# A change to a kernel

A Trainium2 kernel in raw Bass. Each change is traced through the code before it is run; then its result is given, and at the end why.

## The inputs

From the reference program:

~~~python
D_MODEL = 2048
BATCH = 1
SEQ = 512
DEPTH = 1
MIX_WIDTH = D_MODEL
ATTN_WIDTH = MIX_WIDTH // 2
POOL_WIDTH = MIX_WIDTH - ATTN_WIDTH
HEAD_DIM = 64
N_ATTN_HEADS = ATTN_WIDTH // (2 * HEAD_DIM)
ROT_DIM = HEAD_DIM // 4
ROPE_THETA = 500000.0
POOL_WINDOWS = (2, 4, 8, 16)
N_POOL_GROUPS = len(POOL_WINDOWS)
POOL_GROUP = POOL_WIDTH // N_POOL_GROUPS
IN_WIDTH = 4 * ATTN_WIDTH + 2 * POOL_WIDTH
Q_BLOCK = 128
EPS = 1e-6
kernel_name = 'hybrid_diffattn_pool_block'
_drawn_inputs = setup_inputs
def setup_inputs(seed: int = 0) -> dict:
    key = jax.random.key(seed)
    ks = jax.random.split(key, 14)
    nrm = jax.random.normal
    f32 = jnp.float32
    x = nrm(ks[0], (BATCH, SEQ, D_MODEL), f32)
    norm_w = 1.0 + 0.02 * nrm(ks[1], (DEPTH, D_MODEL), f32)
    w_in = nrm(ks[2], (DEPTH, D_MODEL, IN_WIDTH), f32) * D_MODEL ** -0.5
    q_norm_w = 1.0 + 0.02 * nrm(ks[3], (DEPTH, HEAD_DIM), f32)
    k_norm_w = 1.0 + 0.02 * nrm(ks[4], (DEPTH, HEAD_DIM), f32)
    lambda_q1 = 0.1 * nrm(ks[5], (DEPTH, HEAD_DIM), f32)
    lambda_k1 = 0.1 * nrm(ks[6], (DEPTH, HEAD_DIM), f32)
    lambda_q2 = 0.1 * nrm(ks[7], (DEPTH, HEAD_DIM), f32)
    lambda_k2 = 0.1 * nrm(ks[8], (DEPTH, HEAD_DIM), f32)
    subln_w = 1.0 + 0.02 * nrm(ks[9], (DEPTH, 2 * HEAD_DIM), f32)
    w_pool = nrm(ks[10], (DEPTH, N_POOL_GROUPS, POOL_GROUP, POOL_GROUP), f32) * POOL_GROUP ** -0.5
    pool_scale = 1.0 + 0.02 * nrm(ks[11], (DEPTH, POOL_WIDTH), f32)
    w_out = nrm(ks[12], (DEPTH, MIX_WIDTH, D_MODEL), f32) * MIX_WIDTH ** -0.5
    return {'x': x, 'norm_w': norm_w, 'w_in': w_in, 'q_norm_w': q_norm_w, 'k_norm_w': k_norm_w,
            'lambda_q1': lambda_q1, 'lambda_k1': lambda_k1, 'lambda_q2': lambda_q2, 'lambda_k2': lambda_k2,
            'subln_w': subln_w, 'w_pool': w_pool, 'pool_scale': pool_scale, 'w_out': w_out}
def setup_inputs(seed=0):
    import zlib
    import numpy as np
    out = dict(_drawn_inputs(seed))
    spreads = {}
    factors = {'norm_w': 3.41,
     'q_norm_w': 7.305,
     'k_norm_w': 8.0,
     'lambda_q1': 8.0,
     'lambda_q2': 3.2,
     'lambda_k2': 4.922,
     'subln_w': 8.0,
     'pool_scale': 8.0}
    for name, (base, spread) in spreads.items():
        noise = np.random.default_rng([zlib.crc32(name.encode()), seed]).standard_normal(out[name].shape)
        drawn = base * np.exp(spread * noise) if base else spread * noise
        out[name] = __import__('jax').numpy.asarray(drawn.astype(out[name].dtype))
    for name, factor in factors.items():
        out[name] = (out[name] * factor).astype(out[name].dtype)
    return out
~~~

## The kernel

This version passes the check below. Parts that the changes do not touch are left out, as marked.

~~~python
import math
from contextlib import ExitStack
import concourse.bass as bass
from concourse import mybir
F32 = mybir.dt.float32
F32R = mybir.dt.float32r
U8 = mybir.dt.uint8
ALU = mybir.AluOpType
ACT = mybir.ActivationFunctionType
AX_X = mybir.AxisListType.X
P = 128
HEAD_DIM = 64
N_WINDOWS = 4
EPS = 1e-6
LAMBDA_INIT = 0.2
PAD = 8
RAW_SLOTS = 4
W_SLOTS = 4
def hybrid_block(nc, x, norm_w, w_in, q_norm_w, k_norm_w, lq1, lk1, lq2, lk2, subln_w, w_pool,
                 pool_scale, w_out, identity, pair_ones, rope_cos, rope_sin, inv_count, out):
    SEQ, D = x.shape
    KT = D // P
    ST = SEQ // P
    A = w_in.shape[1] // 6
    GC = 256
    ROUNDS = A // GC
    UNITS, HALVES = 24, 48
    G_UNITS, G_HALVES = 4, 8
    IN_HALVES = ROUNDS * HALVES
    NC = 512
    KP = KT // 2
    SH = SEQ // 2
    HN = D // 2
    PASSES = 7
    P_HALVES = 2 * KP
    START = 1
    ITEMS = 2 * ST
    SCALE = 1.0 / math.sqrt(HEAD_DIM)
    XW = SEQ + 2 * PAD
    K, Q, V, GA, U, GP = range(6)
    COLUMNS = (A, 0, 2 * A, 3 * A, 4 * A, 5 * A)
    with ExitStack() as ctx:
        def sb(name, shape, dt=F32):
            return ctx.enter_context(nc.sbuf_tensor(name, shape, dt))
        def sem(name):
            return ctx.enter_context(nc.semaphore(name))
        ARENA = (2 * KT + KT) * SEQ * 4 + RAW_SLOTS * 4096 + 2 * W_SLOTS * 2048 + 3 * 8192 + 2 * 4096 + 2 * 8192 + 21120
        at0 = -(-nc.sbuf_base // 64) * 64
        sb("arena", [P, at0 - nc.sbuf_base + ARENA], U8)
        place = [at0]
        def fixed(name, shape, dt=F32, at=None):
            offset = place[0] if at is None else at
            size = 4
            for n in shape[1:]:
                size *= n
            if at is None:
                place[0] += size
            return nc.alloc_sbuf_tensor_at(name, shape, dt, offset=offset), offset
# ... lines 59 to 74 left out
        tall, _ = fixed("tall", [P, KP, HN], at=q_stack_at)
# ... lines 76 to 107 left out
        x_rstd = sb("x_rstd", [P, ST])
        row_max = sb("row_max", [P, 2])
        neg_max = sb("neg_max", [P, 2])
        row_sum = sb("row_sum", [P, 2])
        row_inv = sb("row_inv", [P, 2])
        coef = sb("coef", [P, 1])
        ps = ctx.enter_context(nc.psum_tensor("ps", [P, 8, 512], F32))
        S0, TB, OB = 4, 6, 7
        OUT_BANKS = ((0, 1, TB, OB), (2, 3, S0, S0 + 1))
        PASS_SET = (0, 1, 0, 1, 0, 1, 0)
        PASS_FRESH = (True, True, False, False, True, True, False)
        PASS_WIDE = (True, True, False, True, False, False, True)
        PASS_LANDED = (16, 16, 16, 32, 16, 48, 48)
        x_rows = mixed[:, :].rearrange("p (t n) -> p t n", t=ST)
        mixed_t = mixed[:, :].rearrange("p (k n) -> p k n", k=KT)
        def block_of(row, col, pair):
            return mixed_t[:, col * KP + 2 * pair:col * KP + 2 * pair + 2, row * SH:(row + 1) * SH]
        def sum_of(pair):
            return form_sum[:, 2 * pair:2 * pair + 2, :]
        def form_fp32(p, pair):
            return (block_of(0, 0, pair), sum_of(pair), block_of(0, 1, pair), sum_of(pair),
                    block_of(1, 0, pair), sum_of(pair), block_of(1, 1, pair))[p]
        def form_pair(split, p, pair):
            at = (p % 2) * (KP // 2) + pair
            return split[:, at, :].rearrange("p (j s) -> p j s", j=2)
        def form_tile(split, p, j, i):
            at = (p % 2) * (KP // 2) + j // 2
            return split[:, at, (j % 2) * SH + i * P:(j % 2) * SH + (i + 1) * P]
        def w_tile(p, j):
            if not PASS_WIDE[p]:
                return tall[:, j, :]
            return raw[:, j, :] if j < RAW_SLOTS else wide_b[:, j - RAW_SLOTS, :]
        def x_part(row, col, b):
            return (x_left, x_right)[col][:, row, b % 2, (b // 2) * NC:(b // 2 + 1) * NC]
        def corner_part(b):
            return corner[:, b % 2, (b // 2) * NC:(b // 2 + 1) * NC]
        norm_row = work[:, 0:D]
        norm_source = work[0:1, D:2 * D]
        def wk(i):
            return work[:, i * 2 * XW:(i + 1) * 2 * XW].rearrange("p (c n) -> p c n", c=2)[:, :, PAD:PAD + SEQ]
        def wk_cols(i, a, b):
            return work[:, i * 2 * XW:(i + 1) * 2 * XW].rearrange("p (c n) -> p c n", c=2)[:, :, a:b]
        def twice(t):
            return t[:, :].unsqueeze(1).to_broadcast([P, 2, SEQ])
# ... lines 152 to 162 left out
        w_hi_ready, w_lo_ready, w_used = sem("w_hi_ready"), sem("w_lo_ready"), sem("w_used")
# ... lines 164 to 172 left out
        head_done, head_normed, head_mixed = sem("head_done"), sem("head_normed"), sem("head_mixed")
        wp_hi_ready, wp_lo_ready = sem("wp_hi_ready"), sem("wp_lo_ready")
        diff_ready, diff_hi_ready, diff_lo_ready = sem("diff_ready"), sem("diff_hi_ready"), sem("diff_lo_ready")
        pool_done, pool_mixed = sem("pool_done"), sem("pool_mixed")
        form_summed, form_hi_ready, form_lo_ready = sem("form_summed"), sem("form_hi_ready"), sem("form_lo_ready")
        wide_in = [sem(f"wide_in{j}") for j in range(KP)]
        tall_in = [sem(f"tall_in{j}") for j in range(KP)]
        wide_added = [sem(f"wide_added{j}") for j in range(KP)]
        tall_added = [sem(f"tall_added{j}") for j in range(KP)]
        x_part_in = [sem(f"x_part_in{i}") for i in range(4)]
        bank_done, first_copied, bank_read = sem("bank_done"), sem("first_copied"), sem("bank_read")
        x_summed, out_stored = sem("x_summed"), sem("out_stored")
# ... lines 185 to 187 left out
        out_tiles = out.rearrange("(t p) n -> p t n", p=P)
        def w_block(row, col, j):
            return w_out_rows[:, row * KP + j, col * HN:(col + 1) * HN]
        def x_block(tensor, row, col):
            return tensor[:, 2 * row:2 * row + 2, col * HN:(col + 1) * HN]
        def p_halves(p, j, part):
            return IN_HALVES + P_HALVES * p + 2 * j + part + 1
        def wait_bank(engine, p, b):
            if b % 2 == 0:
                engine.wait_ge(bank_done, 2 * p + b // 2 + 1)
            else:
                engine.wait_ge(w_used, p_halves(p, KP - 1, b // 2))
        block = ctx.enter_context(nc.Block())
        @block.sync
        def _(sp):
            for t in range(ST):
                sp.dma_start(x_rows[:, t, :], x_tiles[:, t, :]).then_inc(x_in[t], 16)
            def load_in(unit, rnd):
                g, j = divmod(unit, G_UNITS)
                sp.dma_start(raw[:, unit % RAW_SLOTS, :].rearrange("p (k n) -> p k n", k=4),
                             w_in_rows[:, 4 * j:4 * j + 4, bass.ds(rnd * GC + COLUMNS[g], GC)]
                             ).then_inc(raw_in[unit % RAW_SLOTS], 16)
            def load_wide(j):
                sp.dma_start(w_tile(0, j), w_block(0, 0, j)).then_inc(wide_in[j], 16)
            def load_tall(j, row, col):
                sp.dma_start(tall[:, j, :], w_block(row, col, j)).then_inc(tall_in[j], 16)
            def load_x(row, col):
                sp.dma_start((x_left, x_right)[col][:, row], x_block(x_tiles, row, col)
                             ).then_inc(x_part_in[2 * row + col], 16)
            def store(row, col, p):
                sp.wait_ge(bank_read, 4 * p)
                sp.dma_start(x_block(out_tiles, row, col), (x_left, x_right)[col][:, row]).then_inc(out_stored, 16)
            for unit in range(RAW_SLOTS):
                load_in(unit, 0)
            for dst, src in ((ones_pair[:, :], pair_ones), (cos_t[:, :], rope_cos),
                             (sin_t[:, :], rope_sin), (sw[:, :], subln_w),
                             (qw[0:64, :], q_norm_w), (qw[64:128, :], q_norm_w),
                             (kw[0:64, :], k_norm_w), (kw[64:128, :], k_norm_w)):
                sp.dma_start(dst, src).then_inc(const_in, 16)
            for n, src in enumerate((lq1, lq2, lk1, lk2)):
                sp.dma_start(lam_in[:, n, :], src.to_broadcast([P, HEAD_DIM])).then_inc(lam_loaded, 16)
            def swap_halves(unit, rnd):
                if unit == 11:
                    sp.wait_ge(q_low_ready, rnd * 2 + 2)
                    sp.dma_start(q_stack[64:128, 0].bitcast(F32), q_low[0:64].bitcast(F32)).then_inc(q_moved, 16)
                    sp.dma_start(q_stack[0:64, 1].bitcast(F32), q_low[64:128].bitcast(F32)).then_inc(q_moved, 16)
                if unit == 10:
                    sp.wait_ge(qk_hi_ready, rnd * 4 + 2)
                    sp.dma_start(kh_twice[64:128, 0].bitcast(F32), kh_twice[0:64, 0].bitcast(F32)).then_inc(k_moved, 16)
                    sp.dma_start(kh_twice[0:64, 1].bitcast(F32), kh_twice[64:128, 1].bitcast(F32)).then_inc(k_moved, 16)
                    sp.wait_ge(k_low_ready, rnd * 2 + 2)
                    sp.dma_start(kl_twice[64:128, 0].bitcast(F32), kl_twice[0:64, 0].bitcast(F32)).then_inc(k_moved, 16)
                    sp.dma_start(kl_twice[0:64, 1].bitcast(F32), kl_twice[64:128, 1].bitcast(F32)).then_inc(k_moved, 16)
            with sp.Fori(0, ROUNDS - 1) as r:
                for unit in range(UNITS):
                    sp.wait_ge(w_lo_ready, r * HALVES + 2 * unit + 2)
                    nxt = unit + RAW_SLOTS
                    if nxt < UNITS:
                        load_in(nxt, r)
                    else:
                        load_in(nxt - UNITS, r + 1)
                    swap_halves(unit, r)
            r = ROUNDS - 1
            for unit in range(UNITS):
                sp.wait_ge(w_lo_ready, r * HALVES + 2 * unit + 2)
                nxt = unit + RAW_SLOTS
                if nxt < UNITS:
                    load_in(nxt, r)
                else:
                    load_wide(nxt - UNITS)
                swap_halves(unit, r)
            sp.wait_ge(head_done, ROUNDS * 2)
            for j in range(RAW_SLOTS, KP):
                load_wide(j)
            sp.wait_ge(pool_done, ROUNDS)
            sp.wait_ge(w_used, IN_HALVES)
            for p in range(PASSES):
                for j in range(KP):
                    if p == 0 or p == 1:
                        if j % 2 == 1:
                            sp.wait_ge(w_lo_ready, p_halves(p, j, 1))
                            load_tall(4 * p + j // 2, 1, 0)
                        if j == 2:
                            load_x(1 - p, 0)
                        if p == 1 and j == 6:
                            load_x(1, 1)
                    if p == 2:
                        sp.wait_ge(w_lo_ready, p_halves(p, j, 1))
                        load_tall(j, 0, 1)
                    if p == 3 and j == 0:
                        load_x(0, 1)
                    if p == 3 and j == 2:
                        store(0, 0, 2)
                    if p == 4:
                        sp.wait_ge(w_lo_ready, p_halves(p, j, 1))
                        load_tall(j, 1, 1)
                    if p == 5 and j == 2:
                        store(1, 1, 4)
                    if p == 6 and j == 2:
                        store(0, 1, 5)
            for b in range(4):
                sp.wait_ge(bank_read, 4 * (PASSES - 2) + b + 1)
                i, part = b % 2, b // 2
                sp.dma_start(out_tiles[:, 2 + i, part * NC:(part + 1) * NC], x_part(1, 0, b)).then_inc(out_stored, 16)
            sp.wait_ge(out_stored, 16 * 7)
        @block.gpsimd
        def _(pool):
            pool.wait_ge(norm_row_in, 16)
            nc.gpsimd.partition_broadcast(norm_row, norm_source, P).then_inc(norm_spread, 1)
            def add_wide(p, j, row, col):
                pool.wait_ge(w_lo_ready, p_halves(p, j, 1))
                pool.dma_start(w_tile(0, j), w_block(row, col, j), accum_op=ALU.add).then_inc(wide_added[j], 16)
            for j in range(KP):
                add_wide(0, j, 0, 1)
                if j == 0:
                    pool.wait_ge(pool_mixed, ROUNDS * 2 + START)
                    pool.wait_ge(head_mixed, ROUNDS * 2 + START)
                if j % 2 == 0:
                    pair = j // 2
                    nc.gpsimd.tensor_tensor(sum_of(pair), block_of(1, 0, pair), block_of(1, 1, pair), ALU.subtract
                                            ).then_inc(form_summed, 1)
            for j in range(KP):
                add_wide(1, j, 1, 1)
            for pair in range(KP // 2):
                pool.wait_ge(form_lo_ready, KP // 2 + pair + 1)
                nc.gpsimd.tensor_tensor(sum_of(pair), block_of(0, 0, pair), sum_of(pair), ALU.subtract
                                        ).then_inc(form_summed, 1)
            for pair in range(KP // 2):
                nc.gpsimd.tensor_tensor(block_of(1, 0, pair), block_of(0, 0, pair), block_of(1, 0, pair), ALU.subtract
                                        ).then_inc(form_summed, 1)
            for j in range(KP):
                pool.wait_ge(tall_in[j], 32)
                pool.dma_start(tall[:, j, :], w_block(1, 1, j), accum_op=ALU.add).then_inc(tall_added[j], 16)
            for pair in range(KP // 2):
                pool.wait_ge(form_lo_ready, 3 * (KP // 2) + pair + 1)
                nc.gpsimd.tensor_tensor(sum_of(pair), block_of(0, 1, pair), sum_of(pair), ALU.subtract
                                        ).then_inc(form_summed, 1)
            for j in range(KP):
                add_wide(3, j, 1, 0)
            for row, col in ((1, 1), (0, 1), (1, 0)):
                pool.wait_ge(x_part_in[2 * row + col], 16)
                if (row, col) == (1, 0):
                    pool.wait_ge(bank_read, 4)
                for b in range(4):
                    pool.wait_ge(bank_read, 8 + b + 1)
                    nc.gpsimd.tensor_tensor(x_part(row, col, b), x_part(row, col, b), corner_part(b),
                                            ALU.subtract if row > col else ALU.add).then_inc(x_summed, 1)
        @block.tensor
        def _(pe):
            for t in range(ST):
                pe.wait_ge(x_normed, t + 1)
                if t == 0:
                    pe.wait_ge(ident_in, 16)
                for b in range(2):
                    if t >= 2:
                        pe.wait_ge(h_lo_ready, 2 * (t - 2) + b + 1)
                    bank = 4 * (t % 2) + 2 * b
                    for i in range(8):
                        last = nc.tensor.transpose(ps[:, bank + i // 4, (i % 4) * P:(i % 4 + 1) * P],
                                                   x_rows[:, t, (8 * b + i) * P:(8 * b + i + 1) * P],
                                                   ident[:, :])
                    last.then_inc(x_transposed, 1)
            def products(dst, pairs, first, final):
                for i, (lhs, rhs) in enumerate(pairs):
                    last = nc.tensor.matmul(dst, lhs, rhs, start=first and i == 0,
                                            stop=final and i == len(pairs) - 1, skip_group_check=True)
                return last
            with pe.Fori(0, ROUNDS) as r:
                for m in range(HALVES):
# ... lines 357 to 372 left out
                    for kk in range(2):
                        k = 2 * hk + kk
                        for c in range(2):
                            wcol = slice(kk * GC + c * P, kk * GC + (c + 1) * P)
                            products(ps[:, bank + c, :],
                                     [(w_hi[:, slot, wcol], h_hi[:, k, :]), (w_hi[:, slot, wcol], h_lo[:, k, :])],
                                     k == 0, False)
                    pe.wait_ge(w_lo_ready, r * HALVES + m + 1)
                    for kk in range(2):
                        k = 2 * hk + kk
# ... lines 383 to 387 left out
                    if m in (9, 17):
                        n = int(m == 17)
                        pe.wait_ge(squares_low_ready, r * 4 + n + 1)
                        if n == 0:
                            pe.wait_ge(pool_mixed, r * 2 + START)
                        else:
                            pe.wait_ge(qk_normed, r * 2 + 1)
# ... lines 395 to 445 left out
                    if m in (41, 45):
# ... lines 447 to 450 left out
                        products(ps[:, TB if h else S0, :], [(ones_all_r[:, :], hsq_hi), (ones_all_r[:, :], hsq_lo)],
                                 True, True).then_inc(squares_summed, 1)
                    if m == 47:
                        pe.wait_ge(diff_lo_ready, r + 1 + START)
# ... lines 455 to 462 left out
                                                k == 0, k == 1)
                        last.then_inc(pool_done, 1)
            pe.wait_ge(evacuated, ROUNDS * 4 - 1 + START)
            pe.wait_ge(rstd_ready, ROUNDS * 4 + START)
            pe.wait_ge(head_normed, ROUNDS * 2 + START)
            for h in range(PASSES * P_HALVES):
                p, hj = divmod(h, P_HALVES)
                j, part = divmod(hj, 2)
                slot = h % W_SLOTS
                if hj == 0 and p == 1:
                    pe.wait_ge(evacuated, ROUNDS * 4 + START)
                    pe.wait_ge(pool_mixed, ROUNDS * 2 + START)
                if j % 2 == 0 and part == 0:
                    pe.wait_ge(form_lo_ready, (KP // 2) * p + j // 2 + 1)
                pe.wait_ge(w_lo_ready, IN_HALVES + h + 1)
                for i in range(2):
                    b = 2 * part + i
                    bank = OUT_BANKS[PASS_SET[p]][b]
                    if j == 0 and p == 2:
                        pe.wait_ge(first_copied, b + 1)
                    if j == 0 and p >= 3:
                        pe.wait_ge(bank_read, 4 * (p - 3) + b + 1)
                    hi, lo = form_tile(h_hi, p, j, i), form_tile(h_lo, p, j, i)
                    last = products(ps[:, bank, :],
                                    [(hi, w_hi[:, slot, :]), (lo, w_hi[:, slot, :]), (hi, w_lo[:, slot, :])],
                                    j == 0 and PASS_FRESH[p], j == KP - 1)
                    if j == KP - 1 and i == 0:
                        last.then_inc(bank_done, 1)
                last.then_inc(w_used, 1)
        @block.scalar
        def _(act):
# ... lines 494 to 499 left out
            def x_high(t, b):
                act.wait_ge(x_transposed, 2 * t + b + 1)
                bank = 4 * (t % 2) + 2 * b
                nc.scalar.copy(h_hi[:, 8 * b:8 * b + 8, t * P:(t + 1) * P],
                               ps[:, bank:bank + 2, :].rearrange("p b (k s) -> p (b k) s", s=P)
                               ).then_inc(h_hi_ready, 1)
            def x_stats(t):
                act.wait_ge(x_in[t], 16)
                nc.scalar.activation(at_hi[:, :, :].rearrange("p t n -> p (t n)"), x_rows[:, t, :], ACT.Square,
                                     accum_out=x_ss[:, t:t + 1]).then_inc(x_squared, 1)
                act.wait_ge(x_squared, t + 1)
                nc.scalar.activation(x_rms[:, t:t + 1], x_ss[:, t:t + 1], ACT.Sqrt, bias=eps_t[:, :],
                                     scale=1.0 / D).then_inc(x_rms_ready, 1)
            def split_high(h, rnd, base=0, rounds=HALVES):
                unit, part = divmod(h, 2)
                if part == 0:
                    act.wait_ge(raw_in[unit % RAW_SLOTS],
                                (rnd * (rounds // 2 // RAW_SLOTS) + (base // 2 + unit) // RAW_SLOTS + 1) * 16)
                if h >= W_SLOTS or base:
                    act.wait_ge(w_used, rnd * rounds + base + h - W_SLOTS + 1)
                nc.scalar.copy(w_hi[:, h % W_SLOTS, :], raw[:, unit % RAW_SLOTS, part * 512:part * 512 + 512]
                               ).then_inc(w_hi_ready, 1)
# ... lines 522 to 535 left out
            def rstd(dst, src, width, count):
                act.wait_ge(squares_summed, count)
                nc.scalar.activation(dst, src, ACT.Ln, bias=eps_t[:, :], scale=1.0 / width).then_inc(log_ready, 1)
                act.wait_ge(log_ready, count)
                nc.scalar.activation(dst, dst, ACT.Exp, scale=-0.5).then_inc(rstd_ready, 1)
            def squares(full, high, src):
                nc.scalar.activation(full, src, ACT.Square).then_inc(squares_ready, 1)
                nc.scalar.activation(high, src, ACT.Square).then_inc(squares_ready, 1)
            def form_high(p, pair):
                if p == 0:
                    act.wait_ge(w_used, IN_HALVES - G_HALVES + 2)
                    act.wait_ge(head_mixed, 2 * pair + 2 + START)
                elif p == 1:
                    act.wait_ge(w_used, IN_HALVES - G_HALVES + 4)
                else:
                    act.wait_ge(w_used, p_halves(p - 2, KP - 1, 1))
                if p == 2 or p == 6:
                    act.wait_ge(pool_mixed, ROUNDS * 2 + START)
                elif p > 0:
                    act.wait_ge(form_summed, (KP // 2) * (0, 0, 0, 1, 2, 3)[p] + pair + 1)
                nc.scalar.copy(form_pair(h_hi, p, pair), form_fp32(p, pair)).then_inc(form_hi_ready, 1)
            def split_form_w(h):
                p, hj = divmod(h, P_HALVES)
                j, part = divmod(hj, 2)
                if part == 0:
                    act.wait_ge((wide_in, wide_added, tall_in, wide_added, tall_added, tall_in, wide_added)[p][j],
                                PASS_LANDED[p])
                act.wait_ge(w_used, IN_HALVES + h - W_SLOTS + 1)
                nc.scalar.copy(w_hi[:, h % W_SLOTS, :], w_tile(p, j)[:, part * 512:part * 512 + 512]
                               ).then_inc(w_hi_ready, 1)
            def act_round(r, last_round=False):
                for m in range(1, HALVES + 1):
                    if m in (8, 16):
                        n = m // 8 - 1
                        if n == 0:
                            nc.scalar.preload_act_table_set(LN_EXP)
                        act.wait_ge(w_used, r * HALVES + m)
                        if n == 0:
                            act.wait_ge(pool_mixed, r * 2 + START)
                        squares(wk(3 * n), sq_hi, ps[:, 2 * n:2 * n + 2, :])
                    if m in (10, 18):
# ... lines 577 to 591 left out
                    if m == 4:
                        act.wait_ge(wp_lo_ready, r + START)
                        act.wait_ge(pool_mixed, r * 2 + START)
                        act.dma_start(wp_raw[:, :].rearrange("p (k n) -> p k n", k=2),
                                      w_pool[:, bass.ds(r * 2, 2), :]).then_inc(wp_in, 16)
# ... lines 597 to 608 left out
                    if m == 33:
                        nc.scalar.preload_act_table(ACT.Silu)
                        act.wait_ge(w_used, r * HALVES + 32)
                        act.wait_ge(head_mixed, r * 2 + START)
                        nc.scalar.activation(gate[:, :, :], ps[:, 2:4, :], ACT.Silu).then_inc(evacuated, 1)
                        nc.scalar.preload_act_table_set(LN_EXP)
# ... lines 615 to 630 left out
                    if m in (39, 44):
                        h = int(m == 44)
                        act.wait_ge(head_done, r * 2 + h + 1)
                        act.wait_ge(head_mixed, r * 2 + h + START)
                        act.wait_ge(scored, r * ITEMS + ITEMS)
                        squares(head_out[:, :], hsq_hi, ps[:, OB, :])
# ... lines 637 to 652 left out
                        nc.scalar.activation(wk(0), ps[:, 2:4, :], ACT.Silu).then_inc(evacuated, 1)
                    if last_round and 44 <= m < 47:
                        form_high(0, m - 44)
            with act.Fori(0, ROUNDS - 1) as r:
                act_round(r)
            act_round(ROUNDS - 1, last_round=True)
            form_high(0, KP // 2 - 1)
            for h in range(W_SLOTS, PASSES * P_HALVES):
                p, hj = divmod(h, P_HALVES)
                split_form_w(h)
                if hj in (4, 7, 10, 13) and p + 1 < PASSES:
                    form_high(p + 1, (hj - 4) // 3)
                if p == 1 and hj in (2, 3):
                    for b in (2 * hj - 4, 2 * hj - 3):
                        wait_bank(act, 0, b)
                        nc.scalar.copy(corner_part(b), ps[:, OUT_BANKS[0][b], :]).then_inc(first_copied, 1)
        @block.vector
        def _(dve):
            steps = [0]
            def setup(ins):
                steps[0] += 1
                ins.then_inc(setup_step, 1)
                dve.wait_ge(setup_step, steps[0])
            setup(nc.vector.memset(eps_t[:, :], EPS))
            for started in (head_normed, head_mixed, pool_mixed, wp_lo_ready, diff_lo_ready):
                dve.sem_inc(started, START)
            def x_low(t, b):
                dve.wait_ge(h_hi_ready, 2 * t + b + 1)
                bank = 4 * (t % 2) + 2 * b
                nc.vector.tensor_tensor(h_lo[:, 8 * b:8 * b + 8, t * P:(t + 1) * P],
                                        ps[:, bank:bank + 2, :].rearrange("p b (k s) -> p (b k) s", s=P),
                                        h_hi[:, 8 * b:8 * b + 8, t * P:(t + 1) * P].bitcast(F32), ALU.subtract
                                        ).then_inc(h_lo_ready, 1)
            dve.wait_ge(norm_spread, 1)
            def x_norm(t):
                dve.wait_ge(x_rms_ready, t + 1)
                setup(nc.vector.reciprocal(x_rstd[:, t:t + 1], x_rms[:, t:t + 1]))
                nc.vector.scalar_tensor_tensor(out=x_rows[:, t, :], in0=x_rows[:, t, :], scalar=x_rstd[:, t:t + 1],
                                               in1=norm_row, op0=ALU.mult, op1=ALU.mult).then_inc(x_normed, 1)
            def split_low(h, rnd, base=0, rounds=HALVES):
                unit, part = divmod(h, 2)
                dve.wait_ge(w_hi_ready, rnd * rounds + base + h + 1)
                nc.vector.tensor_tensor(w_lo[:, h % W_SLOTS, :],
                                        raw[:, unit % RAW_SLOTS, part * 512:part * 512 + 512],
                                        w_hi[:, h % W_SLOTS, :].bitcast(F32), ALU.subtract).then_inc(w_lo_ready, 1)
            x_norm(0)
            x_norm(1)
# ... lines 700 to 720 left out
            setup(nc.vector.tensor_scalar(neg_lam[:, :], neg_lam[:, :], LAMBDA_INIT, None, ALU.subtract))
            def form_low(p, pair):
                dve.wait_ge(form_hi_ready, (KP // 2) * p + pair + 1)
                nc.vector.tensor_tensor(form_pair(h_lo, p, pair), form_fp32(p, pair),
                                        form_pair(h_hi, p, pair).bitcast(F32), ALU.subtract
                                        ).then_inc(form_lo_ready, 1)
            def split_form_low(h):
                p, hj = divmod(h, P_HALVES)
                j, part = divmod(hj, 2)
                dve.wait_ge(w_hi_ready, IN_HALVES + h + 1)
                nc.vector.tensor_tensor(w_lo[:, h % W_SLOTS, :], w_tile(p, j)[:, part * 512:part * 512 + 512],
                                        w_hi[:, h % W_SLOTS, :].bitcast(F32), ALU.subtract).then_inc(w_lo_ready, 1)
            def dve_round(r, last_round=False):
                step = [0]
                def chain(ins):
                    step[0] += 1
                    ins.then_inc(dve_step, 1)
                    dve.wait_ge(dve_step, r * STEPS + step[0])
                for m in range(1, HALVES + 1):
# ... lines 740 to 766 left out
                    if m in (16, 20):
                        nc.vector.tensor_tensor(wk(0), wk(2), wk(1), ALU.add).then_inc(qk_rotated, 1)
                    if m in (18, 22):
                        n = int(m == 22)
# ... lines 771 to 777 left out
                    if 1 <= i <= ITEMS and not odd:
# ... lines 779 to 783 left out
                        nc.vector.scalar_tensor_tensor(out=probs[:, 0, :], in0=probs[:, 1, :],
                                                       scalar=coef[:, :], in1=probs[:, 0, :],
                                                       op0=ALU.mult, op1=ALU.add).then_inc(attn_ready, 1)
                    if last_round and m + 3 >= HALVES:
                        split_form_low(m + 3 - HALVES)
# ... lines 789 to 807 left out
                    if m == 26:
                        for h in range(2):
                            dve.wait_ge(v_hi_ready, r * 2 + h + 1)
                            nc.vector.tensor_tensor(v_lo[:, h, :], ps[:, TB + h, :], v_hi[:, h, :].bitcast(F32),
                                                    ALU.subtract).then_inc(v_lo_ready, 1)
                    if m == 42:
                        dve.wait_ge(wp_hi_ready, r + 1)
                        nc.vector.tensor_tensor(wp_lo, wp_raw[:, :], wp_hi.bitcast(F32),
                                                ALU.subtract).then_inc(wp_lo_ready, 1)
                    if m == 41:
                        dve.wait_ge(evacuated, r * 4 + 3 + START)
                        chain(nc.vector.tensor_tensor(wk_cols(1, 1, 527), wk_cols(0, 0, 526), wk_cols(0, 1, 527),
                                                      ALU.add))
                    if m in (43, 47):
# ... lines 822 to 827 left out
                        nc.vector.tensor_tensor(mixed[:, bass.ds(r * (2 * SEQ) + h * SEQ, SEQ)], head_out[:, :],
                                                gate[:, h, :], ALU.mult).then_inc(head_mixed, 1)
                    if m == 43:
                        chain(nc.vector.tensor_tensor(wk_cols(2, 2, 526), wk_cols(1, 1, 525), wk_cols(1, 3, 527),
# ... lines 832 to 836 left out
                    if m == 45:
# ... lines 838 to 840 left out
                        chain(nc.vector.tensor_tensor(wk(4), chosen, twice(inv_cnt), ALU.mult))
                        nc.vector.tensor_tensor(wk(4), wk(4), wk(0), ALU.subtract).then_inc(diff_ready, 1)
                    if m == 46:
                        dve.wait_ge(diff_hi_ready, r + 1)
                        nc.vector.tensor_tensor(diff_lo, wk(4), diff_hi.bitcast(F32), ALU.subtract
                                                ).then_inc(diff_lo_ready, 1)
                    if m == 48:
# ... lines 848 to 850 left out
                        for c in range(2):
                            nc.vector.scalar_tensor_tensor(
                                out=mixed[:, bass.ds(r * (2 * SEQ) + (8 + c) * SEQ, SEQ)], in0=ps[:, S0 + c, :],
                                scalar=p_scale[:, c:c + 1], in1=wk(0)[:, c, :], op0=ALU.mult, op1=ALU.mult
                            ).then_inc(pool_mixed, 1)
                    if last_round and 44 <= m < 47:
                        form_low(0, m - 44)
                assert step[0] == STEPS, step[0]
            with dve.Fori(0, ROUNDS - 1) as r:
                dve_round(r)
            dve_round(ROUNDS - 1, last_round=True)
            def read_bank(p, b):
                wait_bank(dve, p, b)
                bank = ps[:, OUT_BANKS[PASS_SET[p]][b], :]
                if p == 1 and b == 0:
                    dve.wait_ge(x_part_in[2], 16)
                if p == 2 and b == 0:
                    dve.wait_ge(x_part_in[0], 16)
                if p == 3:
                    dve.wait_ge(first_copied, b + 1)
                if p >= 4:
                    dve.wait_ge(x_summed, 4 * (p - 4) + b + 1)
                row, col = (None, (1, 0), (0, 0), None, (1, 1), (0, 1), (1, 0))[p] or (0, 0)
                to = corner_part(b) if p == 3 else x_part(row, col, b)
                if p == 3:
                    ins = nc.vector.tensor_tensor(to, bank, to, ALU.subtract)
                elif p == 4:
                    ins = nc.vector.tensor_tensor(to, to, bank, ALU.subtract)
                else:
                    ins = nc.vector.tensor_tensor(to, bank, to, ALU.add)
                ins.then_inc(bank_read, 1)
            form_low(0, KP // 2 - 1)
            for h in range(W_SLOTS, PASSES * P_HALVES):
                p, hj = divmod(h, P_HALVES)
                split_form_low(h)
                if hj in (4, 7, 10, 13) and p + 1 < PASSES:
                    form_low(p + 1, (hj - 4) // 3)
                if p >= 2 and hj in (2, 3):
                    for b in (2 * hj - 4, 2 * hj - 3):
                        read_bank(p - 1, b)
            for b in range(4):
                read_bank(PASSES - 1, b)
CONSTS = 8
LN_EXP = "natural_log_exp_and_others"
STEPS = 36
ROPE_PARTNER = list(range(8, 16)) + list(range(0, 8)) + list(range(16, 32))
def kernel(x, norm_w, w_in, q_norm_w, k_norm_w, lambda_q1, lambda_k1, lambda_q2, lambda_k2, subln_w,
           w_pool, pool_scale, w_out):
    import numpy as np
    import concourse.bacc as bacc
# ... lines 901 to 906 left out
    inv_freq = (500000.0 ** (-np.arange(0, 2 * half, 2, dtype=np.float64) / (2 * half))).astype(f)
    ang = np.arange(seq, dtype=f)[None, :] * inv_freq[:, None]
    cos, sin = np.cos(ang.astype(np.float64)).astype(f), np.sin(ang.astype(np.float64)).astype(f)
    rope_cos, rope_sin = np.ones((P, seq), f), np.zeros((P, seq), f)
# ... lines 911 to 929 left out
    args = [nc.dram_tensor(f"in_{n}", a.shape, mybir.dt.from_np(a.dtype), kind="ExternalInput").ap()
            for n, a in arrays.items()]
    out = nc.dram_tensor("out", (seq, d), F32, kind="ExternalOutput").ap()
# ... lines 933 to 936 left out
~~~

## The check

Each version is built for the chip and then run in the instruction-level simulator with its race detector on. The run must end, and the outputs must be finite and agree with the reference within bounds. A version can fail by a data race, a semaphore race, a deadlock, NaN or inf, wrong values, a read of memory that it has not written, or a refusal by the build. The simulator fills memory that was never written with NaN and refuses most reads of bytes that still belong to an earlier tile. The race detector takes semaphore waits and drains, with what follows from them, as order. Queue order serves between TensorE's matmuls and transposes, except in the row-tile case below; on another engine it does not order a compute instruction's write after an earlier compute instruction's read, whatever the distance. It also counts as data races, when nothing orders them, two engines on one PSUM bank and 32-partition quadrant, reads included; two matmuls from different row tiles of one tiling mode into one bank and quadrant; and two Pool instructions in which different Q7 cores both read or both write the same 16 partitions, the cores being counted from each operand's start partition. A wait on an engine's compute instruction covers its earlier compute instructions. Most reads of SBUF or PSUM bytes last written under another tensor's name are refused, padding included.

## Change 1, to the kernel above

~~~diff
--- before.py
+++ after.py
@@ -114,10 +114,10 @@
         ps = ctx.enter_context(nc.psum_tensor("ps", [P, 8, 512], F32))
         S0, TB, OB = 4, 6, 7
         OUT_BANKS = ((0, 1, TB, OB), (2, 3, S0, S0 + 1))
-        PASS_SET = (0, 1, 0, 1, 0, 1, 0)
-        PASS_FRESH = (True, True, False, False, True, True, False)
-        PASS_WIDE = (True, True, False, True, False, False, True)
-        PASS_LANDED = (16, 16, 16, 32, 16, 48, 48)
+        PASS_SET = (0, 0, 1, 0, 1, 0, 1)
+        PASS_FRESH = (True, False, True, True, False, True, True)
+        PASS_WIDE = (True, False, True, False, True, False, True)
+        PASS_LANDED = (16, 16, 16, 32, 32, 16, 48)
         x_rows = mixed[:, :].rearrange("p (t n) -> p t n", t=ST)
         mixed_t = mixed[:, :].rearrange("p (k n) -> p k n", k=KT)
         def block_of(row, col, pair):
@@ -125,8 +125,8 @@
         def sum_of(pair):
             return form_sum[:, 2 * pair:2 * pair + 2, :]
         def form_fp32(p, pair):
-            return (block_of(0, 0, pair), sum_of(pair), block_of(0, 1, pair), sum_of(pair),
-                    block_of(1, 0, pair), sum_of(pair), block_of(1, 1, pair))[p]
+            return (block_of(0, 0, pair), block_of(0, 1, pair), sum_of(pair), block_of(0, 1, pair),
+                    sum_of(pair), block_of(1, 0, pair), block_of(1, 1, pair))[p]
         def form_pair(split, p, pair):
             at = (p % 2) * (KP // 2) + pair
             return split[:, at, :].rearrange("p (j s) -> p j s", j=2)
@@ -214,8 +214,7 @@
             def load_x(row, col):
                 sp.dma_start((x_left, x_right)[col][:, row], x_block(x_tiles, row, col)
                              ).then_inc(x_part_in[2 * row + col], 16)
-            def store(row, col, p):
-                sp.wait_ge(bank_read, 4 * p)
+            def store(row, col):
                 sp.dma_start(x_block(out_tiles, row, col), (x_left, x_right)[col][:, row]).then_inc(out_stored, 16)
             for unit in range(RAW_SLOTS):
                 load_in(unit, 0)
@@ -261,30 +260,27 @@
                 load_wide(j)
             sp.wait_ge(pool_done, ROUNDS)
             sp.wait_ge(w_used, IN_HALVES)
-            for p in range(PASSES):
+            for j in range(KP):
+                load_tall(j, 1, 0)
+            load_x(0, 0)
+            for p in range(1, PASSES):
                 for j in range(KP):
-                    if p == 0 or p == 1:
-                        if j % 2 == 1:
-                            sp.wait_ge(w_lo_ready, p_halves(p, j, 1))
-                            load_tall(4 * p + j // 2, 1, 0)
-                        if j == 2:
-                            load_x(1 - p, 0)
-                        if p == 1 and j == 6:
-                            load_x(1, 1)
-                    if p == 2:
+                    if p == 1:
                         sp.wait_ge(w_lo_ready, p_halves(p, j, 1))
-                        load_tall(j, 0, 1)
-                    if p == 3 and j == 0:
+                        load_tall(j, 1, 1)
+                    if p == 2 and j == 0:
+                        load_x(1, 0)
                         load_x(0, 1)
                     if p == 3 and j == 2:
-                        store(0, 0, 2)
-                    if p == 4:
-                        sp.wait_ge(w_lo_ready, p_halves(p, j, 1))
-                        load_tall(j, 1, 1)
-                    if p == 5 and j == 2:
-                        store(1, 1, 4)
-                    if p == 6 and j == 2:
-                        store(0, 1, 5)
+                        load_x(1, 1)
+                        sp.wait_ge(bank_read, 4)
+                        store(0, 0)
+                    if p == 6 and j == 0:
+                        sp.wait_ge(x_summed, 4)
+                        store(0, 1)
+                    if p == 6 and j == 4:
+                        sp.wait_ge(x_summed, 16)
+                        store(1, 1)
             for b in range(4):
                 sp.wait_ge(bank_read, 4 * (PASSES - 2) + b + 1)
                 i, part = b % 2, b // 2
@@ -299,39 +295,13 @@
                 pool.dma_start(w_tile(0, j), w_block(row, col, j), accum_op=ALU.add).then_inc(wide_added[j], 16)
             for j in range(KP):
                 add_wide(0, j, 0, 1)
-                if j == 0:
-                    pool.wait_ge(pool_mixed, ROUNDS * 2 + START)
-                    pool.wait_ge(head_mixed, ROUNDS * 2 + START)
-                if j % 2 == 0:
-                    pair = j // 2
-                    nc.gpsimd.tensor_tensor(sum_of(pair), block_of(1, 0, pair), block_of(1, 1, pair), ALU.subtract
-                                            ).then_inc(form_summed, 1)
             for j in range(KP):
-                add_wide(1, j, 1, 1)
-            for pair in range(KP // 2):
-                pool.wait_ge(form_lo_ready, KP // 2 + pair + 1)
-                nc.gpsimd.tensor_tensor(sum_of(pair), block_of(0, 0, pair), sum_of(pair), ALU.subtract
-                                        ).then_inc(form_summed, 1)
-            for pair in range(KP // 2):
-                nc.gpsimd.tensor_tensor(block_of(1, 0, pair), block_of(0, 0, pair), block_of(1, 0, pair), ALU.subtract
-                                        ).then_inc(form_summed, 1)
+                add_wide(2, j, 1, 1)
             for j in range(KP):
-                pool.wait_ge(tall_in[j], 32)
-                pool.dma_start(tall[:, j, :], w_block(1, 1, j), accum_op=ALU.add).then_inc(tall_added[j], 16)
-            for pair in range(KP // 2):
-                pool.wait_ge(form_lo_ready, 3 * (KP // 2) + pair + 1)
-                nc.gpsimd.tensor_tensor(sum_of(pair), block_of(0, 1, pair), sum_of(pair), ALU.subtract
-                                        ).then_inc(form_summed, 1)
+                pool.wait_ge(w_lo_ready, p_halves(3, j, 1))
+                pool.dma_start(tall[:, j, :], w_block(0, 1, j), accum_op=ALU.add).then_inc(tall_added[j], 16)
             for j in range(KP):
-                add_wide(3, j, 1, 0)
-            for row, col in ((1, 1), (0, 1), (1, 0)):
-                pool.wait_ge(x_part_in[2 * row + col], 16)
-                if (row, col) == (1, 0):
-                    pool.wait_ge(bank_read, 4)
-                for b in range(4):
-                    pool.wait_ge(bank_read, 8 + b + 1)
-                    nc.gpsimd.tensor_tensor(x_part(row, col, b), x_part(row, col, b), corner_part(b),
-                                            ALU.subtract if row > col else ALU.add).then_inc(x_summed, 1)
+                add_wide(4, j, 1, 0)
         @block.tensor
         def _(pe):
             for t in range(ST):
@@ -469,7 +439,7 @@
                 p, hj = divmod(h, P_HALVES)
                 j, part = divmod(hj, 2)
                 slot = h % W_SLOTS
-                if hj == 0 and p == 1:
+                if hj == 0 and p == 2:
                     pe.wait_ge(evacuated, ROUNDS * 4 + START)
                     pe.wait_ge(pool_mixed, ROUNDS * 2 + START)
                 if j % 2 == 0 and part == 0:
@@ -478,7 +448,7 @@
                 for i in range(2):
                     b = 2 * part + i
                     bank = OUT_BANKS[PASS_SET[p]][b]
-                    if j == 0 and p == 2:
+                    if j == 0 and p == 1:
                         pe.wait_ge(first_copied, b + 1)
                     if j == 0 and p >= 3:
                         pe.wait_ge(bank_read, 4 * (p - 3) + b + 1)
@@ -549,16 +519,20 @@
                     act.wait_ge(w_used, IN_HALVES - G_HALVES + 4)
                 else:
                     act.wait_ge(w_used, p_halves(p - 2, KP - 1, 1))
-                if p == 2 or p == 6:
+                if p == 1 or p == 6:
                     act.wait_ge(pool_mixed, ROUNDS * 2 + START)
-                elif p > 0:
-                    act.wait_ge(form_summed, (KP // 2) * (0, 0, 0, 1, 2, 3)[p] + pair + 1)
+                elif p == 2:
+                    act.wait_ge(form_summed, pair + 1)
+                elif p == 3 or p == 4:
+                    act.wait_ge(form_summed, KP // 2 + 2 * pair + 2)
+                elif p == 5:
+                    act.wait_ge(form_summed, 3 * (KP // 2) + pair + 1)
                 nc.scalar.copy(form_pair(h_hi, p, pair), form_fp32(p, pair)).then_inc(form_hi_ready, 1)
             def split_form_w(h):
                 p, hj = divmod(h, P_HALVES)
                 j, part = divmod(hj, 2)
                 if part == 0:
-                    act.wait_ge((wide_in, wide_added, tall_in, wide_added, tall_added, tall_in, wide_added)[p][j],
+                    act.wait_ge((wide_in, tall_in, wide_added, tall_in, wide_added, tall_added, wide_added)[p][j],
                                 PASS_LANDED[p])
                 act.wait_ge(w_used, IN_HALVES + h - W_SLOTS + 1)
                 nc.scalar.copy(w_hi[:, h % W_SLOTS, :], w_tile(p, j)[:, part * 512:part * 512 + 512]
@@ -659,13 +633,13 @@
             form_high(0, KP // 2 - 1)
             for h in range(W_SLOTS, PASSES * P_HALVES):
                 p, hj = divmod(h, P_HALVES)
-                split_form_w(h)
-                if hj in (4, 7, 10, 13) and p + 1 < PASSES:
-                    form_high(p + 1, (hj - 4) // 3)
                 if p == 1 and hj in (2, 3):
                     for b in (2 * hj - 4, 2 * hj - 3):
                         wait_bank(act, 0, b)
                         nc.scalar.copy(corner_part(b), ps[:, OUT_BANKS[0][b], :]).then_inc(first_copied, 1)
+                split_form_w(h)
+                if hj in (4, 7, 10, 13) and p + 1 < PASSES:
+                    form_high(p + 1, (hj - 4) // 3)
         @block.vector
         def _(dve):
             steps = [0]
@@ -859,35 +833,77 @@
             with dve.Fori(0, ROUNDS - 1) as r:
                 dve_round(r)
             dve_round(ROUNDS - 1, last_round=True)
+            def form_sum_of(to, left, right):
+                nc.vector.tensor_tensor(to, left, right, ALU.subtract).then_inc(form_summed, 1)
             def read_bank(p, b):
                 wait_bank(dve, p, b)
                 bank = ps[:, OUT_BANKS[PASS_SET[p]][b], :]
-                if p == 1 and b == 0:
+                if p == 1:
+                    dve.wait_ge(x_part_in[0], 16)
+                    to = x_part(0, 0, b)
+                    ins = nc.vector.tensor_tensor(to, bank, to, ALU.add)
+                elif p == 2:
                     dve.wait_ge(x_part_in[2], 16)
-                if p == 2 and b == 0:
-                    dve.wait_ge(x_part_in[0], 16)
-                if p == 3:
+                    to = x_part(1, 0, b)
+                    ins = nc.vector.tensor_tensor(to, bank, to, ALU.add)
+                elif p == 3:
+                    dve.wait_ge(x_part_in[1], 16)
+                    to = x_part(0, 1, b)
+                    ins = nc.vector.tensor_tensor(to, bank, to, ALU.add)
+                elif p == 4:
                     dve.wait_ge(first_copied, b + 1)
-                if p >= 4:
-                    dve.wait_ge(x_summed, 4 * (p - 4) + b + 1)
-                row, col = (None, (1, 0), (0, 0), None, (1, 1), (0, 1), (1, 0))[p] or (0, 0)
-                to = corner_part(b) if p == 3 else x_part(row, col, b)
-                if p == 3:
-                    ins = nc.vector.tensor_tensor(to, bank, to, ALU.subtract)
-                elif p == 4:
-                    ins = nc.vector.tensor_tensor(to, to, bank, ALU.subtract)
+                    ins = nc.vector.tensor_tensor(corner_part(b), bank, corner_part(b), ALU.subtract)
+                elif p == 5:
+                    dve.wait_ge(x_summed, 4 + b + 1)
+                    to = x_part(1, 1, b)
+                    nc.vector.tensor_tensor(to, to, bank, ALU.subtract).then_inc(x_summed, 1)
+                    to = x_part(1, 0, b)
+                    ins = nc.vector.tensor_tensor(to, bank, to, ALU.add)
                 else:
+                    dve.wait_ge(x_summed, 16 + b + 1)
+                    to = x_part(1, 0, b)
                     ins = nc.vector.tensor_tensor(to, bank, to, ALU.add)
                 ins.then_inc(bank_read, 1)
+            def add_corner(row, col, b, op):
+                to = x_part(row, col, b)
+                nc.vector.tensor_tensor(to, to, corner_part(b), op).then_inc(x_summed, 1)
             form_low(0, KP // 2 - 1)
             for h in range(W_SLOTS, PASSES * P_HALVES):
                 p, hj = divmod(h, P_HALVES)
                 split_form_low(h)
                 if hj in (4, 7, 10, 13) and p + 1 < PASSES:
-                    form_low(p + 1, (hj - 4) // 3)
-                if p >= 2 and hj in (2, 3):
+                    pair = (hj - 4) // 3
+                    form_low(p + 1, pair)
+                    if p == 1:
+                        dve.wait_ge(form_lo_ready, 2 * (KP // 2) + pair + 1)
+                        form_sum_of(sum_of(pair), block_of(0, 0, pair), sum_of(pair))
+                        dve.wait_ge(form_summed, KP // 2 + 2 * pair + 1)
+                        form_sum_of(block_of(0, 1, pair), block_of(0, 1, pair), sum_of(pair))
+                if p == 0 and hj in (6, 9, 12, 15):
+                    pair = (hj - 6) // 3
+                    if pair == 0:
+                        dve.wait_ge(head_mixed, ROUNDS * 2 + START)
+                        dve.wait_ge(pool_mixed, ROUNDS * 2 + START)
+                    form_sum_of(sum_of(pair), block_of(1, 0, pair), block_of(1, 1, pair))
+                if p == 3 and hj in (6, 9, 12, 15):
+                    pair = (hj - 6) // 3
+                    form_sum_of(block_of(1, 0, pair), block_of(0, 0, pair), block_of(1, 0, pair))
+                if 2 <= p < 6 and hj in (2, 3):
                     for b in (2 * hj - 4, 2 * hj - 3):
                         read_bank(p - 1, b)
+                if p == 5 and hj in (5, 6, 8, 9):
+                    b = (5, 6, 8, 9).index(hj)
+                    dve.wait_ge(bank_read, 12 + b + 1)
+                    if b == 0:
+                        dve.wait_ge(x_part_in[3], 16)
+                    add_corner(0, 1, b, ALU.add)
+                if p == 5 and hj in (11, 12, 14, 15):
+                    add_corner(1, 1, (11, 12, 14, 15).index(hj), ALU.add)
+                if p == 6 and hj in (2, 3, 4, 5):
+                    read_bank(5, hj - 2)
+                if p == 6 and hj in (7, 8, 9, 10):
+                    dve.wait_ge(bank_read, 16 + hj - 7 + 1)
+                    add_corner(1, 0, hj - 7, ALU.subtract)
             for b in range(4):
                 read_bank(PASSES - 1, b)
 CONSTS = 8
~~~

### Trace

1. Hunks in order.
 - Tables: `PASS_SET`, `PASS_FRESH`, `PASS_WIDE` and `PASS_LANDED` reorder the seven products over OUT_BANKS set 0 (banks 0,1,6,7) and set 1 (2,3,4,5).
 - `form_fp32`: new left operands per pass, from `mixed` and `form_sum`.
 - `store` loses its own wait.
 - SP: eight `load_tall(j, 1, 0)` and `load_x(0, 0)` run with no per-step wait. Later loads and stores move, and two stores wait on `x_summed`.
 - Pool: every tensor_tensor goes. Accumulating DMAs into wide and tall remain.
 - PE: the `evacuated` wait moves to p=2, the `first_copied` wait to p=1.
 - ACT: new `form_summed` targets and landing semaphores. Corner copies precede `split_form_w`.
 - DVE: takes over form sums and corner additions, with new `x_summed` waits.

2. Do the products still give the right sums? Let S = A00-A10+A11.
 - p0 = A00·B00 and p1 = A01·B10 in set 0, not fresh, giving C00.
 - p2 = (A10-A11)(B00+B01) in set 1. p4 = S(B00+B01+B11) accumulates there, and corner becomes that sum minus p0.
 - p3 = (A01-S)·B11, and C01 = corner + p3.
 - p5 = (A00-A10)(B01+B11), and C11 = corner - p5.
 - p6 = A11·(all four B), and C10 = p2 - corner + p5 + p6.
 - Expanding C10: -S(B00+B01+B11) + A00·B00 + (A00-A10)(B01+B11) + A11(B00+B01+B11+B10) = A10·B00 + A11·B10.
 The algebra holds, and `PASS_LANDED` matches: wide_added 16, 32, 48 for p2, p4, p6; tall_in 16, 32 for p1, p3; tall_added 16 for p5.

3. PSUM reuse. At p1 PE waits `first_copied, b + 1` before accumulating on p0. Can ACT reach the copies? They precede the split of h=18. b=0 needs `bank_done` 1 and b=1 needs `w_used` IN+15, both from p0's halves. At hj=3, b=2,3 need `bank_done` 2 and IN+16, also p0 only. The split at hj=4 needs IN+17, which PE reaches after `first_copied` 2. No cycle. p3 waits `bank_read` 1..4 (p1's reads), p4 5..8, p5 9..12, p6 13..16, each the previous use of the same set. p2's first write to banks 2..5 follows `evacuated` and `pool_mixed`. Banks are ordered.

4. Form sums on DVE. In p0, at hj 6, 9, 12, 15, `sum_of` takes A10-A11, so `form_summed` is 1..4. ACT's p2 forms wait `pair + 1`. In p1 each pair makes two increments: pair 0 gives 5, 6 and pair 3 gives 11, 12. The wait `KP // 2 + 2 * pair + 1` is 5 for pair 0 and 11 for pair 3, exactly the S write. p3 and p4 forms wait 6..12, even numbers. p3's `block_of(1, 0, pair)` sums give 13..16, matching `3 * (KP // 2) + pair + 1`. Could `sum_of(pair)` be overwritten while p2's split reads it? ACT's read is behind `form_hi_ready` inside `form_low`, and DVE's is behind `dve.wait_ge(form_lo_ready, 2 * (KP // 2) + pair + 1)`. The overwrite of A01 follows the p1 splits by the same waits.

5. Weight buffers. The second tall load waits `w_lo_ready` for p_halves(1, j, 1), after both ACT and DVE read the tile. The tall accumulate waits p_halves(3, j, 1), by which time B11 had landed. `add_wide(2, ...)` and `add_wide(4, ...)` likewise follow their readers. The Trainium skill's DMA page says an accumulate reads its destination and writes later with nothing holding the bytes, so the earlier DMA's semaphore must be awaited. Here that order comes through ACT's landing wait, then DVE's `w_lo_ready`.

6. The first tall loads. Formerly load 0 waited `w_lo_ready` IN+4, which covered DVE through m=47. Now only `head_done`, `pool_done` and `w_used` IN_HALVES stand before them, and `pool_done` covers DVE only through `diff_lo_ready` at m=46. Does `tall` at `q_stack_at`, or `x_left`, cover `gate` or `head_out`, read at m=47? Those placements are in left-out lines, so this stays open and cannot carry the verdict.

7. `x_part` chains. read_bank(3) fills (0,1), and p5's corner additions wait `bank_read, 12 + b + 1`, which covers both it and corner. SP stores (0,1) after `x_summed` 4. The stores total 3 + 4 = 7, equal to `16 * 7`. `x_part_in` is awaited before each first read.

8. Now `x_summed` by hand. The Pool increments are removed. The remaining ones, all DVE:
 - p=5, hj 5, 6, 8, 9: `add_corner(0, 1, b, ALU.add)`, values 1..4.
 - p=5, hj 11, 12, 14, 15: `add_corner(1, 1, ...)`, values 5..8.
 - p=6, hj 2..5: `read_bank(5, b)` waits `4 + b + 1` = 5..8, already met, and its `nc.vector.tensor_tensor(to, to, bank, ALU.subtract).then_inc(x_summed, 1)` gives 9..12.
 - p=6, hj 7..10: `add_corner(1, 0, hj - 7, ALU.subtract)`, values 13..16.
 SP's `sp.wait_ge(x_summed, 16)` is therefore met. After the loop `read_bank(6, 0)` takes the else arm: `dve.wait_ge(x_summed, 16 + b + 1)`, that is 17.

9. Can anything supply a seventeenth? `read_bank(6, b)` increments `bank_read` only, and sits behind the wait. The START list of `dve.sem_inc` names head_normed, head_mixed, pool_mixed, wp_lo_ready and diff_lo_ready, not `x_summed`. Is read_bank(5) perhaps called twice? `2 <= p < 6` calls it with p-1 = 1..4 only, so no. The final values needed would be 13..16, while the code asks for 17..20.

10. Consequence: DVE stops at 17 and `bank_read` stays at 20. SP's tail waits `bank_read, 4 * (PASSES - 2) + b + 1` = 21 and also stops. PE, ACT and Pool finish their streams, and none of them increments `x_summed`. Every schedule arrives here.

11. Weighing: products, banks, form sums and weight buffers close on named waits. Step 6 is a possible race that depends on unseen placement. The wait for 17 against a total of 16 is certain on the printed lines. The forecast is a hang in the last four bank reads, with an earlier data race from the unguarded tall loads as the lesser possibility.

Verdict before the run: it deadlocks (chance of passing: 3 in 100).

### Result

The version deadlocked.

~~~text
DeadlockException: Deadlock detected!
simulate(): machine quiescent with 6 timeline(s) still parked — deadlock:
  The program has branches, so an instruction said to be still to come may never run.
  Core 0: DVE is stuck at I-4746 (TensorTensor, kernel.py:865): x_summed (Sem205) is 16 and must be >= 17. Everything found on this core that adds to it has run; DVE I-4733 (TensorTensor, kernel.py:869) is the last in program order.
  Core 0: ACT is stuck at I-4762 (EventSemaphore, just after kernel.py:538): barrier_Pool_Activation_PE_DVE_SP_release (Sem97) is 0 and must be >= 1. PL I-4771 (EventSemaphore) would add 4, but comes 1 instruction after I-4770, where PL is stuck.
  Core 0: SP is stuck at I-413 (DMACopy, kernel.py:287): bank_read (Sem204) is 20 and must be >= 21. DVE I-4746 (TensorTensor, kernel.py:865) would add 1, but DVE is stuck at it; 3 more instructions would add to it.
  Core 0: PE is stuck at I-4764 (EventSemaphore, just after kernel.py:322): barrier_Pool_Activation_PE_DVE_SP_release (Sem97) is 0 and must be >= 1. PL I-4771 (EventSemaphore) would add 4, but comes 1 instruction after I-4770, where PL is stuck.
  Core 0: PL is stuck at I-4770 (EventSemaphore, just after kernel.py:295): barrier_Pool_Activation_PE_DVE_SP_gather (Sem96) is 2 and must be >= 4. SP I-4767 (Drain, just after kernel.py:287) would add 1, but comes 5 instructions after I-413, where SP is stuck; 1 more instruction would add to it.
~~~

## Trying a fix

Steps 8 to 10 found this fault: `x_summed` ends at 16, while `read_bank(6, 0)` asks for 17, the value at DVE I-4746. Its missing `bank_read` 21 parks SP at I-413. `add_corner(1, 0, b, ...)` supplies 13 + b, so the target must be `12 + b + 1`.

~~~diff
--- before.py
+++ after.py
@@ -861,5 +861,5 @@
                     ins = nc.vector.tensor_tensor(to, bank, to, ALU.add)
                 else:
-                    dve.wait_ge(x_summed, 16 + b + 1)
+                    dve.wait_ge(x_summed, 12 + b + 1)
                     to = x_part(1, 0, b)
                     ins = nc.vector.tensor_tensor(to, bank, to, ALU.add)
~~~

The last reads now wait for 13 to 16, each the corner subtraction on the same part of `x_part(1, 0, b)`, so the read after that write stays ordered. `bank_read` then reaches 24 and the last four stores run. The store of (1, 1) still waits for 16, past its final write at 12. The remaining risk is step 6: the unguarded first tall loads and `load_x(0, 0)` may race with reads in left-out placements. Chance of passing: 73 in 100.

The patched version passed the check.

The run confirms that DVE's last four bank reads finish, that SP's closing stores run, and that no race is reported; the patched version was not run on a chip. The patch cures the fault and gives up no part of the change. As the forecast says, SP's wait for 16 before `store(1, 1)` stays later than the last write to that part, at 12; 12 there would likely do, though no run shown tests it.

## Why change 1 failed

The rule: a wait for at least a count passes only if increments outside the wait's own reach bring the semaphore to that count. It comes from the code and the message.

Before the change Pool made twelve `x_summed` increments, four per part, and the reads waited `4 * (p - 4) + b + 1`, at most 12, so every target had its producer. The change added the four increments of the C11 subtraction, and the last target was set one group past the real producer.

A chip would hang too: the Trainium skill's page on debugging hangs lists unsatisfiable semaphore waits as a cause.

The trace in hindsight. Steps 8 to 10 decided it and hold, and the run of the patched version bears them out. Step 6 rested on left-out placements. Its doubt is partly settled: the patched version keeps the same early `load_tall(j, 1, 0)` and `load_x(0, 0)` and passes the race detector, so no race is reported there, which says nothing further about a chip.

To carry over. When increments of a counting semaphore move to another engine and into a new order, list every increment with its running value and compare the total with the highest wait, the reads after the main loop included, and see that no increment that a wait needs stands behind that wait.
